# A change to a kernel

A Trainium2 kernel in raw Bass. Each change is traced through the code before it is run; then its result is given, and at the end why.

## The inputs

From the reference program:

~~~python
D_MODEL = 2048
BATCH = 1
SEQ = 512
DEPTH = 1
DEC_BATCH = 8
DEC_SEQ = 1
PAST_LEN = 1024
PAGE_SIZE = 128
HEAD_DIM = 128
MIX_WIDTH = D_MODEL
W_DIFF = MIX_WIDTH // 2
DK_DIFF = HEAD_DIM
DV_DIFF = 2 * HEAD_DIM
H_DIFF = W_DIFF // DV_DIFF
W_DIL = MIX_WIDTH // 4
H_DIL = W_DIL // HEAD_DIM
DILATIONS = ((128, 1), (512, 4), (2048, 16))
MAX_WINDOW = 2048
W_MEM = MIX_WIDTH // 4
H_MEM = W_MEM // HEAD_DIM
N_MEM = 256
IN_WIDTH = 4 * W_DIFF + 4 * W_DIL + 2 * W_MEM
Q_BLOCK = 128
EPS = 1e-6
NEG_INF = -1e30
kernel_name = 'hymba_diff_dilated_mem_decoder_step'
_drawn_inputs = setup_inputs
def setup_inputs(seed: int = 0) -> dict:
    key = jax.random.key(seed)
    ks = jax.random.split(key, 24)
    f = jnp.float32
    n_pages = PAST_LEN // PAGE_SIZE
    n_used = DEC_BATCH * n_pages
    n_pool = n_used + n_used // 4
    win_buf = min(MAX_WINDOW, PAST_LEN)
    nrm = jax.random.normal
    return {
        'x_prompt': nrm(ks[0], (BATCH, SEQ, D_MODEL), f),
        'x_sample': nrm(ks[1], (DEC_BATCH, DEC_SEQ, D_MODEL), f),
        'mem_prompt': nrm(ks[2], (BATCH, N_MEM, D_MODEL), f),
        'cache_k_diff': nrm(ks[3], (DEPTH, n_pool, PAGE_SIZE, H_DIFF, 2, DK_DIFF), f),
        'cache_v_diff': nrm(ks[4], (DEPTH, n_pool, PAGE_SIZE, H_DIFF, DV_DIFF), f),
        'page_table': jax.random.permutation(ks[5], n_pool)[:n_used].reshape(DEC_BATCH, n_pages).astype(jnp.int32),
        'cache_k_win': nrm(ks[6], (DEPTH, DEC_BATCH, win_buf, H_DIL, HEAD_DIM), f),
        'cache_v_win': nrm(ks[7], (DEPTH, DEC_BATCH, win_buf, H_DIL, HEAD_DIM), f),
        'cache_mem_k': nrm(ks[8], (DEPTH, DEC_BATCH, N_MEM, H_MEM, HEAD_DIM), f),
        'cache_mem_v': nrm(ks[9], (DEPTH, DEC_BATCH, N_MEM, H_MEM, HEAD_DIM), f),
        'g_norm': 1.0 + 0.02 * nrm(ks[10], (DEPTH, D_MODEL), f),
        'w_in': nrm(ks[11], (DEPTH, D_MODEL, IN_WIDTH), f) * D_MODEL ** -0.5,
        'lambda_q1': 0.1 * nrm(ks[12], (DEPTH, DK_DIFF), f),
        'lambda_k1': 0.1 * nrm(ks[13], (DEPTH, DK_DIFF), f),
        'lambda_q2': 0.1 * nrm(ks[14], (DEPTH, DK_DIFF), f),
        'lambda_k2': 0.1 * nrm(ks[15], (DEPTH, DK_DIFF), f),
        'g_subln': 1.0 + 0.02 * nrm(ks[16], (DEPTH, DV_DIFF), f),
        'g_mem_norm': 1.0 + 0.02 * nrm(ks[17], (DEPTH, D_MODEL), f),
        'w_mem_kv': nrm(ks[18], (DEPTH, D_MODEL, 2 * W_MEM), f) * D_MODEL ** -0.5,
        'w_out': nrm(ks[19], (DEPTH, MIX_WIDTH, D_MODEL), f) * MIX_WIDTH ** -0.5,
        'g_final': 1.0 + 0.02 * nrm(ks[20], (D_MODEL,), f),
    }
def setup_inputs(seed=0):
    import zlib
    import numpy as np
    out = dict(_drawn_inputs(seed))
    spreads = {}
    factors = {'g_norm': 2.81, 'g_subln': 8.0, 'g_mem_norm': 2.825, 'g_final': 2.868}
    for name, (base, spread) in spreads.items():
        noise = np.random.default_rng([zlib.crc32(name.encode()), seed]).standard_normal(out[name].shape)
        drawn = base * np.exp(spread * noise) if base else spread * noise
        out[name] = __import__('jax').numpy.asarray(drawn.astype(out[name].dtype))
    for name, factor in factors.items():
        out[name] = (out[name] * factor).astype(out[name].dtype)
    return out
~~~

## The kernel

This version passes the check below. Parts that the changes do not touch are left out, as marked.

~~~python
import math
from contextlib import ExitStack
import numpy as np
import concourse.bass as bass
from concourse import mybir
F32 = mybir.dt.float32
F32R = mybir.dt.float32r
I32 = mybir.dt.int32
ALU = mybir.AluOpType
ACT = mybir.ActivationFunctionType
AX_X = mybir.AxisListType.X
P = 128
D_MODEL = 2048
KT = D_MODEL // P
SEQ = 512
NBLK = SEQ // P
DB = 8
TOK = SEQ + DB
HALF = TOK // 2
N_MEM = 256
H = 4
# ... lines 22 to 28 left out
WIN_RING = 8
SPLIT_RING = 4
AHEAD = 3
FIRST_SPLITS = (0, 2, 4, 6, 7)
SOFT_AT = (0, 3, 5, 7, 8)
LATE_KEYS = (1, 2)
PAGE_RING = 6
# ... lines 36 to 61 left out
TWICE = 2
FIRST_PAIRED, LAST_PAIRED = 4, KT - TWICE - 1
# ... lines 64 to 75 stand in the diff
    out += [("y", e, part) for part in (1, 2) for e in range(KT - TWICE, KT)]
    return out
# ... lines 78 to 84 stand in the diff
HALF_KT = KT // 2
def units():
# ... lines 87 to 93 stand in the diff
UNITS_OF_TILES = units()
OPS, START, DONE, PAIRS_OF_TILES = [], [], {}, []
for _u, _tiles in enumerate(UNITS_OF_TILES):
# ... lines 97 to 99 left out
    DONE[_tiles[0]] = START[_u] + (4 if len(_tiles) == 1 else 12)
    if len(_tiles) == 2:
        DONE[_tiles[1]] = START[_u] + 14
        PAIRS_OF_TILES.append(_u)
N_OPS = len(OPS)
UNIT_OF = {n: u for u, tiles in enumerate(UNITS_OF_TILES) for n in tiles}
# ... lines 106 to 111 stand in the diff
SUMS_AT = (("S1", 0, -1), ("S1", 1, 0), ("S2", 0, 1), ("S2", 1, 2), ("S3", 0, 4), ("S3", 1, 5), ("S4", 0, 6), ("S4", 1, 7))
PARTS_AT = (("c1", 2), ("C11", 4), ("U", 8), ("X", 8), ("V", 10), ("C22", 10), ("C12", 12), ("C21", 14))
# ... lines 114 to 117 left out
def raw_loads():
    loads, of_op, of_raw = [], {}, {}
    free = [(-10 + j, j, None) for j in range(WIN_RING)]
    used = [0] * WIN_RING
    for u, tiles in enumerate(UNITS_OF_TILES):
        first, k = START[u], PAIR_AT.get(u)
# ... lines 124 to 127 left out
        for what, i in sources:
            free.sort()
            at, slot, event = free.pop(0)
# ... lines 131 to 135 left out
            else:
                n, r = tiles[what in ("A21", "A22")], i + (2 if what in ("A12", "A22") else 0)
                of_raw[k, what, i] = len(loads)
                if what == "A22":
                    gone.append((first + 12 + i - AHEAD, slot, ("lo", first + 12 + i + 1)))
                else:
                    last = ("S4", i) if what == "A12" else ("S3", i)
# ... lines 143 to 149 stand in the diff
            for i in range(2):
                if a[0] == "A":
                    of_op[START[PAIRS_OF_TILES[k]] + 2 * p + i] = of_raw[k, a, i]
    return loads, of_op, of_raw
LOADS, LOAD_OF_OP, LOAD_OF_RAW = raw_loads()
SQUARES = ((2, 9), (3, 12), (4, 14), (5, 18))
def cat_slot(kind, h, c):
    return {"qd": 2 * h + c, "qw": 2 * H + h, "qm": 3 * H + h, "gm": 3 * H + h}[kind]
# ... lines 158 to 178 left out
G_TILES = (PAGES, PAGES, 2, 2)
WINDOW, MEMORY = 2, 3
# ... lines 181 to 187 left out
def Y_NAT_AT(n):
# ... lines 189 to 191 left out
    if UNIT_OF[n] not in PAIR_AT:
# ... lines 193 to 195 left out
    return DONE[n] + (9 if e % 2 else 5)
T_ADDS = ((2, -11), (0, -10), (1, -9), (4, -8), (5, -7), (3, -4), (6, 1), (7, 1))
T_SPLITS = ((2, 0), (1, 0), (2, 1), (1, 1), (3, 0), (3, 1), (4, 0), (4, 1))
# ... lines 199 to 204 stand in the diff
    slots = [[] for _ in range(n_slots)]
    load = [0.65] * n_slots
    span = [1.4 if s < IN_START else 2.75 for s in range(n_slots)]
    def put(s, kind, what=None, cost=0.0, pe=0.0):
        slots[s].append((kind, what))
        load[s] += cost
        span[s] += pe
# ... lines 212 to 224 left out
    for n, (kind, h, c) in enumerate(TILES):
        s = DONE[n]
        if UNIT_OF[n] not in PAIR_AT:
            put(s + (6, 3)[n] if n < 2 else s, "evac", n, 0.65 if kind in ("gd", "gw") else 1.3 if kind == "gm" else 0.0)
        if kind in ("mk", "mv", "kd", "kw", "vd", "vw"):
            put(s + (7, 5)[n] if n < 2 else s + (2 if n < FIRST_IN else 1), "nat", n)
        if kind == "y":
            put(Y_NAT_AT(n), "ynat", n, 0.8)
            put(Y_NAT_AT(n) + (2 if c == 0 else 0), "ysq", n)
            if (h, c) == (KT - 1, 1):
# ... lines 235 to 237 left out
                for k, later in enumerate((2, 3, 6, 8)):
                    put(s + later, "ys", k)
    for u, k in PAIR_AT.items():
        for j, (_, _, turn) in enumerate(SUMS_AT):
# ... lines 242 to 250 stand in the diff
    for t, (kind, h, i, s) in enumerate(STEPS):
        w = (i + 1) * P
        put(s, "A", t, {"diff": 2.1e-3 * w + 0.3, "mem": 0.7, "dil": 1.04e-3 * w + 0.3}[kind],
# ... lines 254 to 256 left out
        put(s + 2, "B", t, 0.0, 0.11 * (i + 1))
        put(s + 3, "C", t, {"diff": 0.4, "mem": 0.35, "dil": 0.2}[kind], {"diff": 0.43 * (i + 1), "mem": 0.86, "dil": 0.22 * (i + 1)}[kind])
# ... lines 259 to 265 stand in the diff
        order += [("soft", 1)] if item == "soft1" else value_units(*item) + [("do", item)]
    order_late = (key_units(MEMORY) + [("soft", MEMORY)], key_units(WINDOW) + [("soft", WINDOW)])
# ... lines 268 to 271 left out
    at = order.index(("do", (1, LATE_KEYS[0]))) + 1
    order[at:at] = order_late[0]
    at = order.index(("do", (1, LATE_KEYS[1]))) + 1
    order[at:at] = order_late[1]
# ... lines 276 to 282 stand in the diff
    summed, soft_end, keys_end = {}, {}, {}
    for kind, what in order:
# ... lines 285 to 289 left out
        elif kind == "do":
            g, p = what
            for j in range(2):
                summed[g, 2 * p + j] = s + j + (2 if g < WINDOW else 1)
                put(summed[g, 2 * p + j], "do", (g, 2 * p + j), 0.0, 0.45)
        else:
            g, b, t = what
# ... lines 297 to 303 stand in the diff
                    before_g, before_p = PAIRS[i - 2]
                    least = max(least, summed[before_g, 2 * before_p + b % 2])
            while s < least:
# ... lines 307 to 312 left out
    fin0 = max(summed[WINDOW, DB - 1], DONE[AT["vw", 3, 0]] + 2)
    for k in range(3):
# ... lines 315 to 323 stand in the diff
    out = []
    for jobs in slots:
# ... lines 326 to 328 left out
        waits = any(kind == "C" and STEPS[what][0] == "diff" for kind, what in jobs)
        rank["dk"] = rank["dv"] = 3.5 if waits else 8
        for kind, what in sorted(jobs, key=lambda j: rank.get(j[0], 6)):
# ... lines 332 to 352 left out
PLAN = plan()
USE = {(kind, what): use for jobs in PLAN for kind, what, use in jobs}
SLOT = {(kind, what): s for s, jobs in enumerate(PLAN) for kind, what, _ in jobs}
LAST_STEP = {}
for _t, (_kind, _h, _i, _s) in enumerate(STEPS):
    LAST_STEP[_kind, _h] = _t
NAT_K = [n for n, t in enumerate(TILES) if t[0] in ("mk", "kd", "kw")]
# ... lines 360 to 362 left out
KEPT = {}
for _tile in TILES:
    if _tile[0] in KEPT_KINDS:
        KEPT[_tile] = len(KEPT) + 1
TANHS = {n: i for i, n in enumerate(n for n, t in enumerate(TILES) if t[0][0] == "g")}
RECS, SCORES_READ = {}, {}
for _t, _step in enumerate(STEPS):
    if _step[0] != "diff":
        RECS[_t] = len(RECS)
    SCORES_READ[_t] = sum(x[0] != "mem" for x in STEPS[:_t + 1])
Z_FREED, _freed = {}, [0, 0]
for _u, _tiles in enumerate(UNITS_OF_TILES):
# ... lines 375 to 381 stand in the diff
PART_FREED = {1: 1, 2: 5, 3: 2, 4: 4, 5: 6, 6: 7}
BEFORE, _user = {}, {}
# ... lines 384 to 394 left out
YSQ, _n = {}, 0
# ... lines 396 to 401 left out
Q_ROWS = ((0, 4, 0), (4, 4, 1), (12, 4, 0), (8, 4, 1))
# ... lines 403 to 409 left out
def hybrid_decoder(nc, x_prompt, x_sample, mem_prompt, cache_k_diff, cache_v_diff, page_table, cache_k_win,
# ... lines 411 to 414 left out
    with ExitStack() as ctx:
        def sb(name, shape, dt=F32):
            return ctx.enter_context(nc.sbuf_tensor(name, shape, dt))
        def sem(name):
            return ctx.enter_context(nc.semaphore(name))
        arena = sb("arena", [P, 8 * HALF_KT * HALF])
        at = [(nc.sbuf_base - 8 * HALF_KT * HALF * 4)]
        base = at[0]
        def shared(name, shape, dt=F32):
            offset = at[0]
# ... lines 425 to 442 left out
        o_nat = shared("o_nat", [P, 2 * P])
        at[0] = base + 8 * HALF_KT * HALF * 4 - SEQ * 4
# ... lines 445 to 450 stand in the diff
        w_raw = sb("w_raw", [P, WIN_RING, 4 * P])
        w_sum = sb("w_sum", [P, 4, 4 * P])
        at_sum = [nc.sbuf_base - 4 * 4 * P * 4]
        def early(name, shape):
            offset = at_sum[0]
# ... lines 456 to 458 left out
        q_s = early("q_s", [P, KT, DB])
# ... lines 460 to 471 left out
        cat_t = cat[:, :].rearrange("p (k t) -> p k t", k=KT)
        nat = cat[:, 0:NBLK * D_MODEL].rearrange("p (t f) -> p t f", t=NBLK)
        k_nat = sb("k_nat", [P, 3 * HALF])
        part = k_nat[:, :].rearrange("p (i t) -> p i t", i=3)
        tall = sb("tall", [P, 2, TOK])
# ... lines 477 to 517 left out
        s_xsh, s_xsl = sem("sample_hi"), sem("sample_lo")
# ... lines 519 to 523 left out
        s_plo = sem("prep_lo")
        s_raw = [sem(f"weights_loaded{i}") for i in range(WIN_RING)]
        s_hi = sem("weights_hi")
        s_lo = sem("weights_lo")
# ... lines 528 to 533 stand in the diff
        s_bias = [sem("bias_loaded0"), sem("bias_loaded1")]
        s_sfull, s_sfree = sem("scores_full"), sem("scores_free")
        s_tfull, s_tfree = sem("turned_full"), sem("turned_free")
        s_ofull, s_ofree = sem("out_full"), sem("out_free")
        s_max, s_exp, s_rec, s_probs = sem("row_max"), sem("probs_exp"), sem("probs_rec"), sem("probs_ready")
        s_osq, s_orstd = sem("o_squares"), sem("o_rstd")
        s_kout, s_vout = sem("k_stored"), [sem("v_stored0"), sem("v_stored1")]
        s_mvout = sem("mv_stored")
        s_keep = sem("sample_columns_kept")
# ... lines 543 to 552 left out
        s_fin, s_finp = sem("decode_out_dve"), sem("decode_out_rstd")
        s_gated = sem("memory_gated")
# ... lines 555 to 593 left out
        SAMPLE = slice(SEQ, TOK)
        PROD, SNEW, MB, M1, L1, LR, DIAG, SQ = (dc[:, i, :] for i in range(8))
        def scores_of(g):
            if g < WINDOW:
                return dec_s[:, :].rearrange("p (t n) -> p t n", n=64)[:, :, 32 * g:32 * g + 32]
            first = 2 * (g - WINDOW)
# ... lines 600 to 615 left out
        def wait_raw(engine, load):
            _, _, slot, use, _, _ = LOADS[load]
            engine.wait_ge(s_raw[slot], 16 * use)
            return w_raw[:, slot, :]
        def wait_weights(engine, q):
            if q in LOAD_OF_OP:
                return wait_raw(engine, LOAD_OF_OP[q])
            u, o = OPS[q]
            name, i = PRODUCTS[o // 2][0], o % 2
            engine.wait_ge(s_sum, len(SUMS_AT) * PAIR_AT[u] + SUM_TURN[name, i] + 1)
# ... lines 626 to 633 left out
        def wait_tile(engine, n):
            u = UNIT_OF[n]
            if u in PAIR_AT:
# ... lines 637 to 644 stand in the diff
            e = TILES[n][1]
            if e < 2:
                engine.wait_ge(s_gated, H - 1 + e)
                return
            before = AT["y", e - 2, 0]
            engine.wait_ge(s_tfull, USE["ynat", before]["tb"] + 1)
            engine.wait_ge(s_ys, YS_AT[before] + 1)
# ... lines 652 to 660 left out
        def _(sp):
            def weights(load):
                n, r, slot, _, event, _ = LOADS[load]
# ... lines 664 to 668 left out
            def bias_table(i):
                if i >= 2:
                    prev = ("diff", i - 2) if i - 2 < H else ("dil", i - 2 - H)
                    sp.wait_ge(s_sfree, SCORES_READ[LAST_STEP[prev]])
                sp.dma_start(bias[:, i % 2, :], bias_tables[i]).then_inc(s_bias[i % 2], 16)
# ... lines 674 to 682 left out
            def cache_unit(seq, value, g, b, t):
                slot = seq % PAGE_RING
# ... lines 685 to 733 left out
            def slot(s, jobs):
# ... lines 735 to 738 left out
                if s in (8, 9):
                    i = (8, 9).index(s)
                    sp.wait_ge(s_pfull, N_PREP)
# ... lines 742 to 749 stand in the diff
                        1 for o in order[:sent + 1] if o[0] < s):
                    _, value, (g, b, t) = order[sent]
# ... lines 752 to 763 left out
                for kind, what, use in (PLAN[s - 1] if s else []):
# ... lines 765 to 778 left out
                    if kind == "qrows":
                        sp.wait_ge(s_tfree, use["tb"] + 1)
                        first, count, place = Q_ROWS[what]
# ... lines 782 to 830 left out
        def _(pe):
            def prep(pair, u):
# ... lines 833 to 839 left out
                first = 2 if pair == 1 else 0
                for k in range(2):
                    for t in range(2):
                        kt = 2 * u + k
# ... lines 844 to 880 left out
            def quarter(q):
# ... lines 882 to 895 left out
                if n == 0:
                    pe.wait_ge(s_plo, 2 * r + 2)
# ... lines 898 to 900 left out
                for j in range(4):
                    kt = 4 * r + j
# ... lines 903 to 907 left out
                last.then_inc(s_quarter, 1)
            def product(q):
# ... lines 910 to 913 left out
                pe.wait_ge(s_lo, q + 1)
                if i == 0:
                    wait_bank(u, p)
# ... lines 917 to 924 stand in the diff
                    cols = slice(HALF, TOK) if b[2] == "2" else slice(0, HALF)
                    right_hi, right_lo = (x[:, first:first + 4, cols] for x in (act_hi, act_lo))
# ... lines 927 to 932 left out
                last.then_inc(s_quarter, 1)
# ... lines 934 to 936 left out
            def out_ready(use):
                if use["ob"] >= 1:
                    pe.wait_ge(s_ofree, use["ob"])
# ... lines 940 to 949 left out
            def step_scores(t, use):
                kind, h, i, _ = STEPS[t]
                if t and STEPS[t - 1][0] == "mem":
                    pe.wait_ge(s_exp, t)
# ... lines 954 to 972 stand in the diff
                                                mk_T[:, h, :], start=True, stop=True)
                last.then_inc(s_sfull, 1)
# ... lines 975 to 987 left out
            def step_values(t, use):
                kind, h, i, _ = STEPS[t]
                pe.wait_ge(s_tfree, USE["B", t]["tb"] + 1)
                out_ready(use)
                if kind == "diff":
                    pe.wait_ge(s_tfree, USE["nat", AT["vd", h, 1]]["tb"] + 1)
# ... lines 994 to 1051 left out
            def slot(s, jobs):
# ... lines 1053 to 1057 left out
                for kind, what, use in jobs:
# ... lines 1059 to 1087 left out
                    elif kind == "qrows":
                        first, count, _ = Q_ROWS[what]
# ... lines 1090 to 1105 left out
        def _(act):
# ... lines 1107 to 1119 left out
            def prep_hi(pair, u):
# ... lines 1121 to 1125 left out
                first = N_MEM if pair == 1 else 0
                for k in range(2):
                    kt = 2 * u + k
# ... lines 1129 to 1139 left out
            def evac(n):
# ... lines 1141 to 1148 left out
                two = lambda ap: ap.rearrange("p (a t) -> p a t", a=2)
# ... lines 1150 to 1167 left out
                elif kind == "gm":
                    if h == 0:
                        act.wait_ge(s_tfull, USE["nat", NAT_V[-1]]["tb"] + 1)
                        act.wait_ge(s_keep, KEPT["vw", 3, 0])
                    if h >= 2:
                        act.wait_ge(s_gated, h - 1)
                    nc.scalar.activation(two(tall[:, h % 2, :]), zz, ACT.Tanh, scale=0.5).then_inc(s_tanh, 1)
                elif kind[0] == "g":
                    if kind == "gd" and h >= 2:
                        act.wait_ge(s_tfree, USE["D", LAST_STEP["diff", h - 2]]["tb"] + 1)
                    if kind == "gw":
                        if h < 2:
                            act.wait_ge(s_tfree, USE["D", LAST_STEP["diff", 2 + h]]["tb"] + 1)
                        else:
                            act.wait_ge(s_ofree, USE["C", LAST_STEP["dil", h - 2]]["ob"] + 1)
                    act.wait_ge(s_keep, KEPT[kind, h, c] - 1)
                    nc.scalar.activation(two(gate_t[:, gate_slot(kind, h, c), :]), zz, ACT.Tanh, scale=0.5).then_inc(s_tanh, 1)
                else:
                    wait_tall(act, n)
                    if c == 0:
                        nc.scalar.activation(two(tall[:, h % 2, :]), zz, ACT.Copy).then_inc(free, 1)
                    else:
                        a, b = Y_COLS[c]
# ... lines 1191 to 1211 stand in the diff
                kind, h, c = TILES[n]
                act.wait_ge(s_tfull, use["tb"] + 1)
                if kind in ("mk", "kd", "kw"):
# ... lines 1215 to 1220 stand in the diff
                    nc.scalar.activation(mv_nat[:, :, h * P:(h + 1) * P], t_ps[:, 0:N_MEM].rearrange("p (t d) -> p t d", t=2),
                                         ACT.Copy).then_inc(s_tfree, 1)
                else:
                    if kind == "vd" and h >= 2:
                        act.wait_ge(s_ofull, USE["C", LAST_STEP["diff", h - 2]]["ob"] + 1)
                        act.wait_ge(s_vout[h % 2], 32)
                    if kind == "vw":
                        before = ("diff", 2 + h) if h < 2 else ("dil", h - 2)
                        act.wait_ge(s_ofull, USE["C", LAST_STEP[before]]["ob"] + 1)
# ... lines 1230 to 1277 left out
            def slot(s, jobs):
# ... lines 1279 to 1372 left out
        def _(dve):
# ... lines 1374 to 1382 left out
            def prep_lo(pair, u):
# ... lines 1384 to 1386 left out
                first = N_MEM if pair == 1 else 0
                for k in range(2):
                    kt = 2 * u + k
# ... lines 1390 to 1431 left out
            def weight_sum(k, j):
# ... lines 1433 to 1436 left out
                if name == "S3":
                    dve.wait_ge(s_sum, before + SUM_TURN["S2", i] + 1)
                    dve.wait_ge(s_lo, SPLIT_AT[k, "S1", i] + 1)
                if name == "S4":
                    dve.wait_ge(s_lo, SPLIT_AT[k, "S2", i] + 1)
                if k and name in ("S1", "S2"):
                    dve.wait_ge(s_lo, SPLIT_AT[k - 1, "S3" if name == "S1" else "S4", i] + 1)
                if name == "S1":
                    last = nc.vector.tensor_tensor(s1, wait_raw(dve, raw["A21"]), wait_raw(dve, raw["A22"]), ALU.add)
# ... lines 1446 to 1454 left out
            def part_out(k, name):
                u = PAIRS_OF_TILES[k]
                first, second = UNITS_OF_TILES[u]
# ... lines 1458 to 1468 stand in the diff
                    dve.wait_ge(s_pdve, 7 * k + 2)
                    nc.vector.tensor_tensor(X, out, U, ALU.add).then_inc(s_pdve, 1)
                if name == "V":
# ... lines 1472 to 1496 stand in the diff
                nc.vector.tensor_tensor(t2, b22, t1, ALU.subtract).then_inc(s_tsum, 1)
# ... lines 1498 to 1504 stand in the diff
                                        ALU.subtract).then_inc(s_tlo, 1)
            def evac(n):
                kind, h, c = TILES[n]
                if kind[0] == "m":
                    dve.wait_ge(s_quarter, DONE[n])
                    dve.wait_ge(s_ofree, USE["mem", "rstd"]["ob"] + 1)
                    if kind == "mv" and h >= 1:
                        dve.wait_ge(s_tfull, USE["nat", n - 1]["tb"] + 1)
                    dst = mk_T[:, h, :] if kind == "mk" else tall[:, 0, 0:N_MEM]
                    nc.vector.tensor_tensor(dst, z[n % 2][:, n // 2 % 2, 0:N_MEM], r_mem[:, :], ALU.mult).then_inc(s_zfree[n % 2], 1)
                if kind[0] != "g":
                    return
# ... lines 1517 to 1525 stand in the diff
                    out = cat_t[:, cat_slot(kind, h, c), :]
                    nc.vector.scalar_tensor_tensor(out, out, 0.5, slot, ALU.mult, ALU.mult).then_inc(s_gated, 1)
# ... lines 1528 to 1548 left out
            def step_probs(t, use):
# ... lines 1550 to 1558 left out
                else:
# ... lines 1560 to 1564 left out
                    nc.vector.scalar_tensor_tensor(probs[:, 0, 0:w], probs[:, 1, 0:w], st_r[:, tp, 2:3], probs[:, 0, 0:w],
                                                   ALU.mult, ALU.add).then_inc(s_probs, 1)
            def step_out(t, use):
                kind, h, i, _ = STEPS[t]
                if kind == "diff":
# ... lines 1570 to 1577 stand in the diff
                                                   ALU.mult, ALU.mult).then_inc(s_ofree, 1)
                else:
                    dve.wait_ge(s_ofull, use["ob"] + 1)
# ... lines 1581 to 1589 stand in the diff
                    last = nc.vector.scalar_tensor_tensor(cat_t[:, 2 * h + c, cols], t_ps[:, c * P:(c + 1) * P], gsub_c[:, c:c + 1],
                                                          gate_t[:, gate_slot("gd", h, c), cols], ALU.mult, ALU.mult)
                last.then_inc(s_tfree, 1)
            done = [0]
            def key_unit(g, b, t):
                i = ROWS.index((g, b))
                slot = done[0] % PAGE_RING
                s3 = scores_of(g)
                dve.wait_ge(s_qbc[i % 2], 16 * (i // 2 + 1))
                dve.wait_ge(s_page[slot], LANDED[done[0]])
# ... lines 1600 to 1606 left out
            def value_unit(g, b, t):
                i = PAIRS.index((g, b // 2))
                slot = done[0] % PAGE_RING
# ... lines 1610 to 1631 left out
            def soft(g, k, use):
                T = G_TILES[g]
# ... lines 1634 to 1789 left out
            def slot(s, jobs):
                if 2 <= s < N_SPLITS - AHEAD:
                    split_lo(s + AHEAD)
                for kind, what, use in jobs:
# ... lines 1794 to 1812 left out
                    elif kind == "sum":
                        weight_sum(*what)
# ... lines 1815 to 1821 stand in the diff
                        step_probs(what, use)
                    elif kind == "C":
# ... lines 1824 to 1859 left out
        def _(pool):
# ... lines 1861 to 1865 left out
            def token_rstd(i):
                cols = slice(0, 2) if i == 0 else slice(i, i + 1)
                pool.wait_ge(s_ss, ORDER_OF[i] + 1)
                if i == 0:
# ... lines 1870 to 1875 stand in the diff
                if kind[0] == "q":
                    t = cat_slot(kind, h, c)
                    dst, src = q_s[:, t, :], cat_t[:, t, SAMPLE]
# ... lines 1879 to 1884 left out
                nc.gpsimd.tensor_copy(dst, src).then_inc(s_keep, 1)
# ... lines 1886 to 1888 left out
            def y_sample_add(n):
                e = TILES[n][1]
                wait_tile(pool, n)
                nc.gpsimd.tensor_tensor(ys_T[:, e, :], tall[:, e % 2, SAMPLE], xs_T[:, e, :], ALU.add).then_inc(s_ys, 1)
            def y_rstd(half):
                i, j = ((HEAD, NBLK), (0, HEAD))[half]
                pool.wait_ge(s_yr, half + 1)
                nc.gpsimd.tensor_tensor(y_r[:, i:j], y_sum[:, i:j], power[:, i:j], ALU.pow).then_inc(s_yrp, 1)
            pool.wait_ge(s_init, 2)
            def slot(s, jobs):
                for kind, what, use in jobs:
# ... lines 1900 to 1903 left out
                    elif kind == "xs" and what == 2:
                        pool.wait_ge(s_ofree, use["ob"] + 1)
                        sample_rstd(s_xsp)
                    elif kind == "ys" and what == 1:
                        pool.wait_ge(s_ofree, use["ob"] + 1)
                        sample_rstd(s_ysn)
                    elif kind == "ynat" and TILES[what][2] != 2:
# ... lines 1911 to 1918 stand in the diff
                        link(nc.gpsimd.tensor_scalar(st_q[:, 1, 1:2], st_q[:, 0, 0:1], 1.0 / (2 * P), EPS, ALU.mult, ALU.add))
                        if t >= 1:
                            pool.wait_ge(s_ofree, USE["C", t - 1]["ob"] + 1)
                        nc.gpsimd.tensor_tensor(st_q[:, 1, 0:1], st_q[:, 1, 1:2], power[:, 0:1], ALU.pow).then_inc(s_orstd, 1)
                    elif kind == "fin" and what == 1:
                        pool.wait_ge(s_ofree, use["ob"] + 1)
# ... lines 1925 to 1934 left out
def kernel(**inputs):
# ... lines 1936 to 1941 left out
    for name, a in given.items():
        arrays[f"in_{name}_dram"] = a
        args.append(nc.dram_tensor(f"in_{name}_dram", a.shape, mybir.dt.from_np(a.dtype), kind="ExternalInput").ap())
    for i, shape in enumerate(_OUTS):
        args.append(nc.dram_tensor(f"out_{i}_dram", shape, F32, kind="ExternalOutput").ap())
    args.append(nc.dram_tensor("q_rows_dram", (KT * DB, P), F32, kind="Internal").ap())
# ... lines 1948 to 1950 left out
~~~

## The check

Each version is built for the chip and then run in the instruction-level simulator with its race detector on. The run must end, and the outputs must be finite and agree with the reference within bounds. A version can fail by a data race, a semaphore race, a deadlock, NaN or inf, wrong values, a read of memory that it has not written, or a refusal by the build. The simulator fills memory that was never written with NaN and refuses most reads of bytes that still belong to an earlier tile.

## Change 1, to the kernel above

~~~diff
--- before.py
+++ after.py
@@ -64,12 +64,13 @@
 HEAD = 2
 Y_BLOCKS = (tuple(range(NBLK)), tuple(range(HEAD, NBLK)), tuple(range(HEAD)))
 Y_COLS = ((0, TOK), (HEAD * P, TOK), (0, HEAD * P))
+FIRST_QM = 4
 def tiles():
     out = [("mk", j, 0) for j in range(H)] + [("mv", j, 0) for j in range(H)]
-    out += [("qd", h, c) for h in range(H) for c in range(2)]
+    out += [("qm", j, 0) for j in range(FIRST_QM)] + [("qd", h, c) for h in range(H) for c in range(2)]
     for h in range(H):
         out += [(kind, h, c) for kind in ("kd", "vd", "gd") for c in range(2)]
-    out += [("qm", j, 0) for j in range(H)] + [("qw", j, 0) for j in range(H)] + [("kw", j, 0) for j in range(H)]
+    out += [("qm", j, 0) for j in range(FIRST_QM, H)] + [("qw", j, 0) for j in range(H)] + [("kw", j, 0) for j in range(H)]
     out += [(kind, j, 0) for j in range(H) for kind in ("vw", "gw")]
     out += [("gm", j, 0) for j in range(H)]
     out += [("y", e, 0) for e in range(KT - TWICE)]
@@ -78,7 +79,7 @@
 TILES = tiles()
 AT = {t: n for n, t in enumerate(TILES)}
 N_TILES = len(TILES)
-FIRST_IN = AT["qd", 0, 0]
+FIRST_IN = 2 * H
 FIRST_OUT = AT["y", 0, 0]
 N_PREP = KT // 2
 PRODUCTS = (("A11", "B11"), ("A12", "B21"), ("S1", "T1"), ("S2", "T2"), ("S3", "T3"), ("S4", "B22"), ("A22", "T4"))
@@ -87,7 +88,7 @@
     out, n = [], 0
     while n < N_TILES:
         kind, e, c = TILES[n]
-        paired = kind == "y" and c == 0 and FIRST_PAIRED <= e <= LAST_PAIRED
+        paired = kind == "qd" or kind == "y" and c == 0 and FIRST_PAIRED <= e <= LAST_PAIRED
         out.append((n, n + 1) if paired else (n,))
         n += len(out[-1])
     return out
@@ -106,6 +107,8 @@
 PAIR_AT = {u: k for k, u in enumerate(PAIRS_OF_TILES)}
 IN_START = START[UNIT_OF[FIRST_IN]]
 IN_END = START[UNIT_OF[FIRST_OUT]]
+Q_PAIRS = H
+Q_END = START[PAIRS_OF_TILES[Q_PAIRS - 1]] + 14
 FIRST_KEPT = START[UNIT_OF[AT["y", KT - TWICE, 1]]]
 FIRST_AGAIN = START[UNIT_OF[AT["y", KT - TWICE, 2]]]
 N_SPLITS = FIRST_AGAIN
@@ -143,7 +146,7 @@
                     j = SUM_TURN[last]
                     gone.append((first + SUMS_AT[j][2], slot, ("sum", len(SUMS_AT) * k + j + 1)))
             used[slot] += 1
-            loads.append((n, r, slot, used[slot], event, at + (1 if first >= IN_END else AHEAD + 1)))
+            loads.append((n, r, slot, used[slot], event, at + (1 if first >= IN_END or IN_START + 8 <= first < Q_END else AHEAD + 1)))
         free += gone
     for k in range(len(PAIRS_OF_TILES)):
         for p, (a, _) in enumerate(PRODUCTS):
@@ -199,6 +202,9 @@
 T_SPLIT_AT = (-4, 2, 2, 3, 4, 4, 6, 8)
 HEADS_AT = ((0, 1, 2, 3), (4, 5, 6, 7), (8, 9, 10, 11), (12, 13, 14), (15,))
 RESIDUAL_AT = (3, 20, 46, 74)
+X_SUM_AT = tuple(IN_START + 1 + j // 2 for j in range(HALF_KT))
+X_ADD_AT = tuple(IN_START + 5 + 3 * j // 4 for j in range(HALF_KT))
+X_SPLIT_AT = tuple(IN_START + 11 + j for j in range(HALF_KT))
 T_ADDED = tuple(1 + max(j for j, (kt, _) in enumerate(T_ADDS) if kt // 4 <= half) for half in range(2))
 def plan():
     n_slots = N_OPS + 8
@@ -242,9 +248,9 @@
             put(START[u] + turn, "sum", (k, j))
         for part, turn in PARTS_AT:
             put(START[u] + turn, "part", (k, part))
-    put(DONE[AT["qd", 1, 1]] + 1, "qrows", 0)
-    put(DONE[AT["qd", 3, 1]] + 1, "qrows", 1)
-    put(DONE[AT["qm", 3, 0]] + 1, "qrows", 2)
+    put(Q_END + 1, "qrows", 0)
+    put(Q_END + 2, "qrows", 1)
+    put(max(Q_END + 6, DONE[AT["qm", 3, 0]] + 1), "qrows", 2)
     put(DONE[AT["qw", 3, 0]] + 1, "qrows", 3)
     put(DONE[AT["vw", 3, 0]] + 3, "kvrows", 0)
     put(DONE[AT["vw", 3, 0]] + 4, "kvrows", 1)
@@ -259,7 +265,7 @@
         if kind == "diff":
             put(s + 4, "D", t, 0.55, 0.22)
     new_key = {0: AT["kd", 1, 1], 1: AT["kd", 3, 1], WINDOW: AT["kw", 3, 0], MEMORY: 0}
-    queries = {0: AT["qd", 1, 1], 1: AT["qd", 3, 1], WINDOW: AT["qw", 3, 0], MEMORY: AT["qm", 3, 0]}
+    ready = {0: Q_END + 4, 1: Q_END + 5, WINDOW: DONE[AT["qw", 3, 0]] + 4, MEMORY: max(Q_END + 9, DONE[AT["qm", 3, 0]] + 4)}
     order = key_units(0) + [("soft", 0)] + key_units(1)
     values = [(0, p) for p in range(4)] + ["soft1"] + [(1, p) for p in range(4)]
     for item in values:
@@ -276,7 +282,7 @@
     order += tail
     cost = lambda kind, what: 1.4 if kind == "dk" and what[0] >= WINDOW else 1.0
     n_units = sum(cost(*o) for o in order if o[0] in ("dk", "dv"))
-    first, end = DONE[AT["qd", 1, 1]] + 4, DONE[AT["gw", 3, 0]] - 2
+    first, end = Q_END + 4, DONE[AT["gw", 3, 0]] - 2
     room = [max(0.3, 1.5 * span[s] - load[s]) for s in range(n_slots)]
     total = sum(room[first:end])
     s, passed, done = first, 0.0, 0
@@ -297,7 +303,7 @@
             while s < end - 1 and passed + room[s] < done * total / n_units:
                 passed += room[s]
                 s += 1
-            least = DONE[queries[g]] + 4 if kind == "dk" else soft_end[g] + 1
+            least = ready[g] if kind == "dk" else soft_end[g] + 1
             if kind == "dv":
                 i = PAIRS.index((g, b // 2))
                 if i >= 2:
@@ -315,9 +321,12 @@
         put(max(fin0 + (0, 3, 5)[k], DONE[AT["gw", 3, 0]] + (0, 0, 1)[k]), "fin", k, 0.8)
     assert STEPS[-1][3] + 3 < IN_END - 4 and fin0 + 5 < IN_END - 10
     for j, (kt, turn) in enumerate(T_ADDS):
-        put(IN_END + turn, "T", ("add", j))
+        put(X_SUM_AT[j], "T", ("sum", j))
+        put(X_ADD_AT[j], "T", ("add", j))
+        put(IN_END + turn, "T", ("add", HALF_KT + j))
     for j in range(len(T_SPLITS)):
-        put(IN_END + T_SPLIT_AT[j], "T", ("split", j))
+        put(X_SPLIT_AT[j], "T", ("split", j))
+        put(IN_END + T_SPLIT_AT[j], "T", ("split", len(T_SPLITS) + j))
     rank = {"ynat": 5.5, "norm": 8, "evac": 0, "part": 0, "sum": 0, "P": 1, "B": 2, "D": 3, "C": 4, "A": 5, "do": 7, "dk": 8, "dv": 8}
     used = {"tb": 1, "ob": 0, "sb": 0}
     bank = {"consts": "tb", "lambda": "ob", "nat": "tb", "ynat": "tb", "qrows": "tb", "kvrows": "tb", "A": "sb", "B": "tb", "C": "ob", "D": "tb"}
@@ -375,7 +384,6 @@
     if len(_tiles) == 1:
         _freed[_u % 2] += 1
         Z_FREED[_u] = _freed[_u % 2]
-assert all(Z_FREED[UNIT_OF[_n]] == _n // 2 + 1 for _n in range(FIRST_OUT))
 def product_bank(k, p):
     a, b, c = ((0, 1, 2), (2, 0, 1), (1, 2, 0))[k % 3]
     return divmod((a, b, c, 3, a, b, 3)[p], 2)
@@ -445,6 +453,7 @@
         probs_T = shared("probs_T", [P, SEQ])
         t_hi = {t: operand(f"t{t}_hi", 2 * t - 2, F32R) for t in range(1, 5)}
         t_lo = {t: operand(f"t{t}_lo", 2 * t - 1, F32R) for t in range(1, 5)}
+        x_full = nc.alloc_sbuf_tensor_at("x_full", [P, HALF_KT, 2, TOK], F32, offset=base)
         t_raw = {t: operand(f"t{t}_raw", place, F32) for t, place in ((1, 4), (3, 5), (2, 6), (4, 7))}
         act_hi = sb("act_hi", [P, KT, TOK], F32R)
         act_lo = sb("act_lo", [P, KT, TOK], F32R)
@@ -528,6 +537,7 @@
         s_sum = sem("weights_summed")
         s_quarter = sem("quarter_multiplied")
         s_pact, s_pdve = sem("part_copied"), sem("parts_added")
+        s_xfull = sem("tokens_added")
         s_tadd, s_tsum, s_thi, s_tlo = sem("t_operands_set"), sem("t_chain"), sem("t_operands_hi"), sem("t_operands_lo")
         s_zfree = [sem("z0_free"), sem("z1_free")]
         s_tanh = sem("gate_tanh")
@@ -637,8 +647,6 @@
                 k = PAIR_AT[u]
                 first = n == UNITS_OF_TILES[u][0]
                 engine.wait_ge(s_pdve, 7 * k + (6 if first else 7))
-            elif n < FIRST_OUT:
-                engine.wait_ge(s_zfree[n % 2], n // 2 + 1)
             else:
                 engine.wait_ge(s_zfree[u % 2], Z_FREED[u])
         def wait_tall(engine, n):
@@ -742,8 +750,10 @@
                     sp.wait_ge(s_ss, 1)
                     sp.wait_ge(s_ss1, 1)
                     sp.dma_start(nat[:, i, :], x_t[i]).then_inc(s_tok[4 + i], 16)
-                if s in (30, 31):
-                    bias_table(s - 30)
+                if s in (Q_END + 1, Q_END + 2):
+                    if s == Q_END + 1:
+                        sp.wait_ge(s_quarter, Q_END)
+                    bias_table(s - Q_END - 1)
                 if s == 32:
                     sp.wait_ge(s_small, 16 * 2)
                 while sent < len(order) and order[sent][0] <= s + 3 and sent < PAGE_RING + sum(
@@ -917,8 +927,8 @@
                 b = PRODUCTS[p][1]
                 if b[0] == "T":
                     t = int(b[1])
-                    if k == 0:
-                        pe.wait_ge(s_tlo, T_SPLITS.index((t, i)) + 1)
+                    if k in (0, Q_PAIRS):
+                        pe.wait_ge(s_tlo, len(T_SPLITS) * (k // Q_PAIRS) + T_SPLITS.index((t, i)) + 1)
                     right_hi, right_lo = (x[:, 4 * i:4 * i + 4, :] for x in (t_hi[t], t_lo[t]))
                 else:
                     first = (HALF_KT if b[1] == "2" else 0) + 4 * i
@@ -954,19 +964,17 @@
                 elif t:
                     pe.wait_ge(s_sfree, SCORES_READ[t - 1])
                 if kind == "diff":
-                    n = AT["kd", h, 1]
-                    pe.wait_ge(s_zfree[n % 2], n // 2 + 1)
+                    wait_tile(pe, AT["qd", h, 1])
+                    wait_tile(pe, AT["kd", h, 1])
                     for c in range(2):
                         last = nc.tensor.matmul(s_ps[:, c, 0:(i + 1) * P], cat_t[:, 2 * h + c, i * P:(i + 1) * P],
                                                 kT_t[:, key_slot("kd", h, c), 0:(i + 1) * P], start=True, stop=True)
                 elif kind == "dil":
-                    n = AT["kw", h, 0]
-                    pe.wait_ge(s_zfree[n % 2], n // 2 + 1)
+                    wait_tile(pe, AT["kw", h, 0])
                     last = nc.tensor.matmul(s_ps[:, 0, 0:(i + 1) * P], cat_t[:, 2 * H + h, i * P:(i + 1) * P],
                                             kT_t[:, key_slot("kw", h, 0), 0:(i + 1) * P], start=True, stop=True)
                 else:
-                    n = AT["qm", h, 0]
-                    pe.wait_ge(s_zfree[n % 2], n // 2 + 1)
+                    wait_tile(pe, AT["qm", h, 0])
                     for c in range(2):
                         b = 2 * i + c
                         last = nc.tensor.matmul(s_ps[:, c, 0:N_MEM], cat_t[:, 3 * H + h, b * P:(b + 1) * P],
@@ -1191,21 +1199,22 @@
                         nc.scalar.activation(tall[:, h % 2, a:b], zb[:, c - 1, 0:b - a], ACT.Copy).then_inc(free, 1)
             def part_copy(k):
                 act.wait_ge(s_quarter, START[PAIRS_OF_TILES[k]] + 2)
-                if k == 0:
-                    act.wait_ge(s_kout, 16 * len(NAT_K))
-                else:
+                if k in (0, Q_PAIRS):
+                    act.wait_ge(s_kout, 16 * (H if k == 0 else len(NAT_K)))
+                if k:
                     act.wait_ge(s_pdve, 7 * (k - 1) + 2)
                 nc.scalar.activation(part[:, 0, :], product_out(k, 0), ACT.Copy).then_inc(s_pact, 1)
             def operand_hi(j):
-                t, half = T_SPLITS[j]
-                if j == 0:
+                again, i = divmod(j, len(T_SPLITS))
+                t, half = T_SPLITS[i]
+                if j == len(T_SPLITS):
                     act.wait_ge(s_ofull, USE["C", LAST_STEP["dil", 3]]["ob"] + 1)
                     act.wait_ge(s_keep, len(KEPT))
                     for i in range(2):
                         act.wait_ge(s_vout[i], 16 * (4 + 2))
-                act.wait_ge(s_tadd, T_ADDED[half])
+                act.wait_ge(s_tadd, HALF_KT + T_ADDED[half] if again else HALF_KT)
                 if t >= 3:
-                    act.wait_ge(s_tlo, T_SPLITS.index((t - 2 if t == 3 else 2, half)) + 1)
+                    act.wait_ge(s_tlo, len(T_SPLITS) * again + T_SPLITS.index((t - 2 if t == 3 else 2, half)) + 1)
                 kts = slice(4 * half, 4 * half + 4)
                 nc.scalar.activation(t_hi[t][:, kts, :], t_raw[t][:, kts, :], ACT.Copy).then_inc(s_thi, 1)
             def natural(n, use):
@@ -1215,6 +1224,8 @@
                     i = NAT_K.index(n)
                     if i >= 1:
                         act.wait_ge(s_kout, 16 * i)
+                    if i == H:
+                        act.wait_ge(s_pdve, 7 * Q_PAIRS)
                     w = N_MEM if kind == "mk" else SEQ
                     nc.scalar.activation(k_nat[:, 0:w], t_ps[:, 0:w], ACT.Copy).then_inc(s_tfree, 1)
                 elif kind == "mv":
@@ -1458,11 +1469,18 @@
                 c1, U, X = (part[:, i, :] for i in range(3))
                 p = {"C11": 1, "X": 2, "C22": 2, "U": 3, "V": 4, "C12": 5, "C21": 6}[name]
                 out = product_out(k, p)
+                below, above = slice(0, HALF), slice(HALF, TOK)
+                queries = k < Q_PAIRS
+                if queries:
+                    row1, row2 = (cat_t[:, cat_slot(*TILES[n]), :] for n in (first, second))
+                else:
+                    row1, row2 = tall[:, 0, :], tall[:, 1, :]
                 dve.wait_ge(s_quarter, START[u] + 2 * p + 2)
                 if name == "C11":
                     dve.wait_ge(s_pact, k + 1)
-                    wait_tall(dve, first)
-                    nc.vector.tensor_tensor(tall[:, 0, 0:HALF], out, c1, ALU.add).then_inc(s_pdve, 1)
+                    if not queries:
+                        wait_tall(dve, first)
+                    nc.vector.tensor_tensor(row1[:, below], out, c1, ALU.add).then_inc(s_pdve, 1)
                 if name == "U":
                     nc.vector.tensor_tensor(U, out, c1, ALU.add).then_inc(s_pdve, 1)
                 if name == "X":
@@ -1472,25 +1490,38 @@
                     nc.vector.tensor_tensor(U, out, U, ALU.add).then_inc(s_pdve, 1)
                 if name == "C22":
                     dve.wait_ge(s_pdve, 7 * k + 4)
-                    wait_tall(dve, second)
-                    nc.vector.tensor_tensor(tall[:, 1, HALF:TOK], out, U, ALU.add).then_inc(s_pdve, 1)
+                    if not queries:
+                        wait_tall(dve, second)
+                    nc.vector.tensor_tensor(row2[:, above], out, U, ALU.add).then_inc(s_pdve, 1)
                 if name == "C12":
-                    nc.vector.tensor_tensor(tall[:, 0, HALF:TOK], out, X, ALU.add).then_inc(s_pdve, 1)
+                    nc.vector.tensor_tensor(row1[:, above], out, X, ALU.add).then_inc(s_pdve, 1)
                 if name == "C21":
-                    nc.vector.tensor_tensor(tall[:, 1, 0:HALF], out, U, ALU.add).then_inc(s_pdve, 1)
+                    nc.vector.tensor_tensor(row2[:, below], out, U, ALU.add).then_inc(s_pdve, 1)
+            def token_sum(j):
+                dve.wait_ge(s_plo, 3 * N_PREP)
+                dve.wait_ge(s_xsl, 1)
+                for i in range(2):
+                    kt = HALF_KT * i + j
+                    last = nc.vector.tensor_tensor(x_full[:, j, i, :], act_hi[:, kt, :].bitcast(F32), act_lo[:, kt, :].bitcast(F32), ALU.add)
+                last.then_inc(s_xfull, 1)
             def operand_add(j):
-                kt = T_ADDS[j][0]
-                if j == 0:
-                    dve.wait_ge(s_fin, 3)
-                if kt < H:
-                    dve.wait_ge(s_ofree, USE["C", LAST_STEP["dil", kt]]["ob"] + 1)
-                if kt >= 6:
-                    dve.wait_ge(s_ofull, USE["C", LAST_STEP["dil", 3]]["ob"] + 1)
-                b11, b12 = cat_t[:, kt, 0:HALF], cat_t[:, kt, HALF:TOK]
-                b21, b22 = cat_t[:, HALF_KT + kt, 0:HALF], cat_t[:, HALF_KT + kt, HALF:TOK]
+                if j < HALF_KT:
+                    kt = j
+                    upper, lower = x_full[:, kt, 0, :], x_full[:, kt, 1, :]
+                    dve.wait_ge(s_xfull, kt + 1)
+                else:
+                    kt = T_ADDS[j - HALF_KT][0]
+                    upper, lower = cat_t[:, kt, :], cat_t[:, HALF_KT + kt, :]
+                    if j == HALF_KT:
+                        dve.wait_ge(s_fin, 3)
+                    if kt < H:
+                        dve.wait_ge(s_ofree, USE["C", LAST_STEP["dil", kt]]["ob"] + 1)
+                    if kt >= 6:
+                        dve.wait_ge(s_ofull, USE["C", LAST_STEP["dil", 3]]["ob"] + 1)
+                    if kt >= H:
+                        dve.wait_ge(s_gated, kt - H + 1)
+                b11, b12, b21, b22 = upper[:, 0:HALF], upper[:, HALF:TOK], lower[:, 0:HALF], lower[:, HALF:TOK]
                 t1, t2, t3, t4 = (t_raw[t][:, kt, :] for t in (1, 2, 3, 4))
-                if kt >= H:
-                    dve.wait_ge(s_gated, kt - H + 1)
                 nc.vector.tensor_tensor(t1, b12, b11, ALU.subtract).then_inc(s_tsum, 1)
                 nc.vector.tensor_tensor(t3, b22, b12, ALU.subtract)
                 dve.wait_ge(s_tsum, 2 * j + 1)
@@ -1498,7 +1529,7 @@
                 dve.wait_ge(s_tsum, 2 * j + 2)
                 nc.vector.tensor_tensor(t4, b21, t2, ALU.subtract).then_inc(s_tadd, 1)
             def operand_lo(j):
-                t, half = T_SPLITS[j]
+                t, half = T_SPLITS[j % len(T_SPLITS)]
                 kts = slice(4 * half, 4 * half + 4)
                 dve.wait_ge(s_thi, j + 1)
                 nc.vector.tensor_tensor(t_lo[t][:, kts, :], t_raw[t][:, kts, :], t_hi[t][:, kts, :].bitcast(F32),
@@ -1517,9 +1548,10 @@
                 slot = tall[:, h % 2, :] if kind == "gm" else gate_t[:, gate_slot(kind, h, c), :]
                 dve.wait_ge(s_tanh, TANHS[n] + 1)
                 two = slot.rearrange("p (a t) -> p a t", a=2)
-                nc.vector.scalar_tensor_tensor(two, two, 1.0, z[n % 2][:, :, 0:HALF], ALU.add, ALU.mult).then_inc(s_zfree[n % 2], 1)
+                u = UNIT_OF[n]
+                nc.vector.scalar_tensor_tensor(two, two, 1.0, z[u % 2][:, :, 0:HALF], ALU.add, ALU.mult).then_inc(s_zfree[u % 2], 1)
                 if kind == "gm":
-                    dve.wait_ge(s_zfree[n % 2], n // 2 + 1)
+                    wait_tile(dve, n)
                     dve.wait_ge(s_ofree, USE["C", LAST_STEP["mem", 3]]["ob"] + 1)
                     _, _, free, last_use = turned_bank((WINDOW, DB - 1))
                     dve.wait_ge(free, last_use + 1)
@@ -1570,8 +1602,7 @@
                     dve.wait_ge(s_orstd, t + 1)
                     nc.vector.tensor_scalar(o_nat[:, :], o_ps[:, 0:2 * P], st_q[:, 1, 0:1], None, ALU.mult).then_inc(s_ofree, 1)
                 elif kind == "dil":
-                    n = AT["gw", h, 0]
-                    dve.wait_ge(s_zfree[n % 2], n // 2 + 1)
+                    wait_tile(dve, AT["gw", h, 0])
                     dve.wait_ge(s_ofull, use["ob"] + 1)
                     cols = slice(i * P, (i + 1) * P)
                     nc.vector.scalar_tensor_tensor(cat_t[:, 2 * H + h, cols], o_ps[:, 0:P], 0.5, gate_t[:, gate_slot("gw", h, 0), cols],
@@ -1581,9 +1612,8 @@
                     nc.vector.tensor_copy(cat_t[:, 3 * H + h, 2 * i * P:2 * (i + 1) * P], o_ps[:, 0:2 * P]).then_inc(s_ofree, 1)
             def step_gate(t, use):
                 kind, h, i, _ = STEPS[t]
-                n = AT["gd", h, 1]
-                dve.wait_ge(s_zfree[n % 2], n // 2 + 1)
-                dve.wait_ge(s_zfree[(n - 1) % 2], (n - 1) // 2 + 1)
+                for c in range(2):
+                    wait_tile(dve, AT["gd", h, c])
                 dve.wait_ge(s_tfull, use["tb"] + 1)
                 cols = slice(i * P, (i + 1) * P)
                 for c in range(2):
@@ -1815,7 +1845,7 @@
                     elif kind == "part" and what[1] != "c1":
                         part_out(*what)
                     elif kind == "T":
-                        (operand_add if what[0] == "add" else operand_lo)(what[1])
+                        {"sum": token_sum, "add": operand_add, "split": operand_lo}[what[0]](what[1])
                     elif kind == "A":
                         step_max(what, use)
                     elif kind == "P":
@@ -1870,6 +1900,14 @@
                     pool.wait_ge(s_ss1, 1)
                 link(nc.gpsimd.tensor_scalar(tok_r[:, cols], tok_ss[:, cols], 1.0 / D_MODEL, EPS, ALU.mult, ALU.add))
                 nc.gpsimd.tensor_tensor(tok_r[:, cols], tok_r[:, cols], power[:, cols], ALU.pow).then_inc(s_rr, 1)
+            def keep_first():
+                pool.wait_ge(s_lo, Q_END)
+                if FIRST_QM:
+                    for j in range(FIRST_QM):
+                        wait_tile(pool, AT["qm", j, 0])
+                    nc.gpsimd.tensor_copy(q_s[:, 3 * H:3 * H + FIRST_QM, :], cat_t[:, 3 * H:3 * H + FIRST_QM, SAMPLE]).then_inc(s_keep, FIRST_QM)
+                wait_tile(pool, AT["qd", H - 1, 1])
+                nc.gpsimd.tensor_copy(q_s[:, 0:2 * H, :], cat_t[:, 0:2 * H, SAMPLE]).then_inc(s_keep, 2 * H)
             def keep(n):
                 kind, h, c = TILES[n]
                 wait_tile(pool, n)
@@ -1911,8 +1949,10 @@
                         y_sample_add(what)
                     elif kind == "mean":
                         y_rstd(what)
-                    elif kind == "evac" and TILES[what] in KEPT:
+                    elif kind == "evac" and TILES[what] in KEPT and DONE[what] > Q_END:
                         keep(what)
+                    elif (kind, what) == ("part", (Q_PAIRS - 1, "C21")):
+                        keep_first()
                     elif kind == "C" and STEPS[what][0] == "diff":
                         t = what
                         pool.wait_ge(s_osq, t + 1)
~~~

### Trace

1. Hunks in order.
 - Constants and `tiles()`: `FIRST_QM = 4` moves all four qm tiles ahead of qd; `FIRST_IN = 2 * H` stays 8.
 - `units()`: the eight qd tiles become four pairs; `Q_PAIRS`, `Q_END` are new.
 - `raw_loads`: issue slots of some weight loads.
 - `X_SUM_AT`, `X_ADD_AT`, `X_SPLIT_AT`, `plan()`: qrows, `ready`, decode start, "T" jobs.
 - A removed assert on `Z_FREED`; `x_full` in the arena; `s_xfull`; `wait_tile`.
 - SP: bias tables after `Q_END`.
 - PE: `s_tlo` for k in (0, 4); `wait_tile` in scores.
 - ACT: `part_copy`, `operand_hi`, `natural`.
 - DVE: `part_out` into `cat_t`, `token_sum`, `operand_add`, `operand_lo`, gates, output steps.
 - Pool: `keep_first`, and a condition on `keep`.

2. Slots. With four operations per single unit, mk and mv take 0 to 31, so `IN_START` is 32. The qm units start at 32, 36, 40, 44. The qd pairs are units 12 to 15, starting at 48, 62, 76, 90, and `Q_END` is 104. kd starts at 104. The y pairs become k = 4 to 8. So `Q_PAIRS = H` is the first y pair, and `k // Q_PAIRS` gives 0 or 1 where `k in (0, Q_PAIRS)`.

3. Does `x_full` collide with the T operands? Its size is 8 x 2 x 520 x 4 = 33280 bytes from `base`. One operand is 8 x 260 x 4 = 8320 bytes, so `x_full` covers places 0 to 3 exactly. The raw tensors sit at places 4, 5, 6, 7. `operand_add` therefore reads places 0 to 3 and writes 4 to 7. t1 and t2, hi and lo, overwrite `x_full`, and `act.wait_ge(s_tadd, HALF_KT + T_ADDED[half] if again else HALF_KT)` makes ACT wait for all eight adds. No overlap in time.

4. t3 and t4 hi take places 4 and 6, over t1_raw and t2_raw. In the first pass t = 3 waits for `T_SPLITS.index((1, half)) + 1`, t = 4 for the index of (2, half), both on `s_tlo`. In the second pass 8 is added. Does half 0 of t3_hi touch half 1 of t1_raw? The kt ranges are the same in both, so only matching halves meet. t3_lo and t4_lo subtract in place.

5. Counts of the chain. `s_xfull` is kt + 1 after `token_sum(kt)`; both additions precede the increment on the one DVE. `operand_add(j)` raises `s_tsum` twice, waiting for 2j + 1 and 2j + 2: j = 0 gives 1, 2; j = 7 gives 15, 16; j = 8 gives 17, 18; j = 15 gives 31, 32. `operand_lo(j)` waits `s_thi` for j + 1, j up to 15. PE at k = 0 wants at most 8 and at k = 4 at most 16. The inner `for i in range(2)` in `operand_hi` spoils `i`, but `t, half` were taken before it.

6. Can DVE wait for itself? Sums are at 33 to 36, adds at 37 to 42, splits at 43 to 50. T1 is first multiplied at 52, after splits at 44 and 46; T4 at 60, after 49 and 50. `token_sum` waits for `s_plo` at 24 and `s_xsl` at 1. `s_plo` is raised by `prep_lo` on DVE itself. If the last prep stood after slot 33 this would deadlock. The lines that place the preps are left out, so this stays open.

7. Who holds the arena at slot 33? Bias tables move to slots 105 and 106, behind `sp.wait_ge(s_quarter, Q_END)`. That wait also stands ahead, in SP's program, of page loads: the first decode unit is at 108 and loads go at most three slots early, at 105 at the earliest. kd's evacuation follows its own products, 104 onward, so ACT's writes to key and gate space come after the last T read. Whether `mk_T` or `mv_nat` lies in the arena stands in omitted lines.

8. `part` aliases `k_nat`. Pair 0 waits for `s_kout` at 64, the four mk stores; pair 4 waits for all. The first kd has i = 4 and waits `s_pdve` at 28, which is the end of pair 3. For k = 1 to 3 the `s_pdve` wait is 7(k-1) + 2, when c1 has been read by C11 and U. DVE's write of U follows C11's wait on `s_pact`. Guarded on both sides.

9. Query rows. C11 writes 0:260 of row one, C12 260:520; C22 260:520 of row two, C21 0:260. All 520 columns are written. Seven increments per pair remain; `wait_tile` asks for 7k + 6 or 7k + 7, and C12 and C21 are sixth and seventh. Skipping `wait_tall` is sound because `tall` is not written here. `nat` shares `cat`: its PE readers precede the products that these writes wait for. Does a single qd evacuation scale q? That branch is left out, so an unscaled pair result cannot be excluded as wrong from print.

10. Removed `n // 2 + 1` waits. Four pairs make n - u equal 4 from kd on, so the parity of n and u agrees, but counts fall by two per semaphore. `wait_tile` uses `Z_FREED[u]`, and the scores, gates, dil outputs and gm were all moved to it. For h = 0, qd is covered by 7, for h = 3 by 28. The bank waits of singles after pairs are in omitted lines; `BEFORE` and `_user` look like a general table but are not seen.

11. Pool. `q_s` lies in `w_sum` by `early`. `pool.wait_ge(s_lo, Q_END)` means all 104 splits are finished, so no reader of `w_sum` from the pairs remains. KEPT gives qm 1 to 4 and qd 5 to 12 if the kinds contain them; `keep_first` adds 4 and then 8, in that order. Later tiles have DONE at least 108 and pass `DONE[what] > Q_END`; qm ends by 48 and does not keep twice. The qrows jobs at 105 and 106 follow. Their own wait is unseen. An increment of 4 or 8 by a compute instruction: the Trainium skill's overview lists "compute semaphores by 1" as a constraint, so this is a residual build risk, though it describes an increment and no printed check refuses a larger one.

12. Weight ring at `Q_END`. Pair 3 frees raw slots at 94, 94, 95, 95, 96, 97, 99, 100. kd loads issue four later: 98, 98, 99, 99, 100, 101, 103, 104. Their splits come at 101 to 108. Each load is issued ahead of its split. From 40 to 47 the loads issue one slot after freeing, earlier than before. No cycle.

13. Operands. `token_sum` reads two SBUF tensors from partition 0, with F32R bitcast to F32. The Pool copies are SBUF to SBUF, so the rule that GpSimd cannot touch PSUM is respected.

14. Weighing. No printed line gives a certain fault. The open points are the prep slots, arena tenants, a possible q scale and the larger increments. The riskiest new access is the overwrite of `x_full` by `t_hi`, closed by the `s_tadd` wait at `HALF_KT`. The matching edits on every engine suggest the version will pass; a deadlock in `token_sum` or a race in the arena would be the next most likely.

Verdict before the run: it passes the check (chance of passing: 73 in 100).

### Result

The version passed the check.

## Why change 1 passed

A near version deadlocked:

~~~text
DeadlockException: Deadlock detected!
simulate(): machine quiescent with 19 timeline(s) still parked — deadlock:
  Core 0: DVE waits for ACT, ACT waits for PE, PE waits for DVE.
  Core 0: DVE is stuck at I-16479 (TensorScalarPtr, kernel
~~~

From that version to this one:

~~~diff
--- before.py
+++ after.py
@@ -80,5 +80,5 @@
 AT = {t: n for n, t in enumerate(TILES)}
 N_TILES = len(TILES)
-FIRST_IN = AT["qd", 0, 0]
+FIRST_IN = 2 * H
 FIRST_OUT = AT["y", 0, 0]
 N_PREP = KT // 2
~~~

One place to break is the time at which T1 is ready. `FIRST_IN = 2 * H` fixes it at 8, the first qm tile, so `IN_START` is 32. `X_SPLIT_AT` then gives 43 to 50; the T1 splits, indices 1 and 3, fall at 44 and 46. The first qd pair starts at 48, and its S1×T1 product is at operations 52 and 53, where PE waits on `s_tlo`.

The near version has `AT["qd", 0, 0]`. With qm moved ahead that is 12, so `IN_START` is 48. Sums move to 49 to 52, adds to 53 to 58 and splits to 59 to 66; the T1 splits come at 60 and 62. PE would stop at 52 at the latest. DVE must pass its slots 53 to 59 first, and `split_lo(s + AHEAD)` at slot 53 asks for weights 56. With `SPLIT_RING = 4`, ACT likely cannot write those until operation 52 frees the place. Had the run come so far, that would give a circle of the message's shape: DVE waits for ACT, ACT for PE, PE for DVE. The exact instruction stays open, since the split code is not printed. Even past it, part U at 56 would wait for that product.

The rule, from the code: on DVE's in-order program, a producer must stand ahead of any wait that needs its consumer.

The trace in hindsight. The forecast was right. Step 2 decided it: `IN_START` 32; step 6 adds T1 splits at 44 and 46, T1 multiplied at 52. But they did not ask what `IN_START` would be had `FIRST_IN` followed qd, and step 14 named the `x_full` overwrite as riskiest instead. Steps 10 and 12 each have a false sentence. Step 10 has "counts fall by two per semaphore". Eight qd tiles leave the single count, four of each parity: for the first kd, n is 20 and u is 16, and the wait falls from 11 to 7, by four. Step 12 has "From 40 to 47", which is too narrow: `IN_START + 8 <= first < Q_END` holds for every unit that starts from 40 to 90, the four qd pairs included. The result settles for the simulator the doubts about prep slots, arena tenants, q scaling and the increments of 4 and 8. Steps 6, 7, 9, 10 and 11 rested partly on left-out lines; the chip was not run.

To carry over. When tiles are reordered in a kernel whose slots are derived from a marker tile, recompute each derived slot and check that, on the in-order engine, every producer stands before the first wait that needs its consumer.
